# A change to a kernel

A Trainium2 kernel in raw Bass. Each change is traced through the code before it is run; then its result is given, and at the end why.

## The inputs

From the reference program:

~~~python
D_MODEL = 2048
BATCH = 1
SEQ = 256
DEPTH = 1
HEAD_DIM = 128
MOBA_HEADS = 8
MOBA_WIDTH = MOBA_HEADS * HEAD_DIM
MOBA_BLOCK = 256
MOBA_TOPK = 3
MOBA_Q_CHUNK = 16
DN_HEADS = 8
DN_WIDTH = DN_HEADS * HEAD_DIM
DN_CONV = 4
DN_CHUNK = 64
NORM_EPS = 1e-6
IN_SPLITS = (MOBA_WIDTH, MOBA_WIDTH, MOBA_WIDTH, MOBA_WIDTH,
             3 * DN_WIDTH, DN_WIDTH,
             DN_HEADS, DN_HEADS,
             D_MODEL, D_MODEL)
IN_WIDTH = sum(IN_SPLITS)
kernel_name = "moba_gated_deltanet_hybrid"
_drawn_inputs = setup_inputs
def setup_inputs(seed: int = 0) -> dict:
    key = jax.random.key(seed)
    ks = jax.random.split(key, 12)
    f32 = jnp.float32
    nrm = lambda k, shape, scale: jax.random.normal(k, shape, f32) * scale
    x = jax.random.normal(ks[0], (BATCH, SEQ, D_MODEL), f32)
    norm_gain = 1.0 + nrm(ks[1], (DEPTH, D_MODEL), 0.02)
    w_in = nrm(ks[2], (DEPTH, D_MODEL, IN_WIDTH), D_MODEL ** -0.5)
    conv_w = nrm(ks[3], (DEPTH, DN_CONV, 3 * DN_WIDTH), DN_CONV ** -0.5)
    a_log = jnp.log(jax.random.uniform(ks[4], (DEPTH, DN_HEADS), f32, 1.0, 16.0))
    dt = jnp.exp(jax.random.uniform(ks[5], (DEPTH, DN_HEADS), f32, math.log(1e-3), math.log(1e-1)))
    dt_bias = dt + jnp.log(-jnp.expm1(-dt))
    dn_norm_gain = 1.0 + nrm(ks[6], (DEPTH, HEAD_DIM), 0.02)
    w_branch_a = nrm(ks[7], (DEPTH, MOBA_WIDTH, D_MODEL), MOBA_WIDTH ** -0.5)
    w_branch_b = nrm(ks[8], (DEPTH, DN_WIDTH, D_MODEL), DN_WIDTH ** -0.5)
    w_out = nrm(ks[9], (DEPTH, D_MODEL, D_MODEL), D_MODEL ** -0.5)
    final_norm_gain = 1.0 + nrm(ks[10], (D_MODEL,), 0.02)
    return {"x": x, "norm_gain": norm_gain, "w_in": w_in, "conv_w": conv_w,
            "a_log": a_log, "dt_bias": dt_bias, "dn_norm_gain": dn_norm_gain,
            "w_branch_a": w_branch_a, "w_branch_b": w_branch_b, "w_out": w_out,
            "final_norm_gain": final_norm_gain}
def setup_inputs(seed=0):
    import zlib
    import numpy as np
    out = dict(_drawn_inputs(seed))
    spreads = {}
    factors = {'norm_gain': 4.98, 'dn_norm_gain': 8.0, 'final_norm_gain': 2.866}
    for name, (base, spread) in spreads.items():
        noise = np.random.default_rng([zlib.crc32(name.encode()), seed]).standard_normal(out[name].shape)
        drawn = base * np.exp(spread * noise) if base else spread * noise
        out[name] = __import__('jax').numpy.asarray(drawn.astype(out[name].dtype))
    for name, factor in factors.items():
        out[name] = (out[name] * factor).astype(out[name].dtype)
    return out
~~~

## The kernel

This version passes the check below. Parts that the changes do not touch are left out, as marked.

~~~python
from contextlib import ExitStack
import concourse.bass as bass
from concourse import mybir
ALU = mybir.AluOpType
ACT = mybir.ActivationFunctionType
AX_X = mybir.AxisListType.X
F32 = mybir.dt.float32
F32R = mybir.dt.float32r
P = 128
SEQ, D = 256, 2048
T = SEQ // P
KT = D // P
H = 8
W = H * P
CH = 512
OFF_A = 0
OFF_B = 4 * W
OFF_BETA = 8 * W
OFF_GATE = OFF_BETA + 2 * H
NG = 2 * D // CH
NC = D // CH
RING = 4
UK = 2
UNITS = 3 * KT // UK
SLOTS = 3 * KT
LEAD = 3
BU = H // UK
OU = KT // UK
FIRST_A = H * UNITS
FIRST_B = FIRST_A + NC * BU
FIRST_O = FIRST_B + NC * BU
LEVELS = 6
EPS = 1e-6
SCALE = float(P) ** -0.5
FAR = -1e30
C_CONV, C_G, C_CUM, C_BETA, C_REST, C_SLOPE, C_ALL = 0, 12, 14, 16, 18, 19, 20
XU = KT // UK
S_TURN, S_DEC, S_KK = 18, 20, 24
S_Y = [31, 35, 39, 43, 47, 51]
S_XY = [y + 1 for y in S_Y]
S_XT = [y - 1 for y in S_Y]
# ... lines 42 to 44 left out
M_TURN, M_QK, M_EXP, M_PT, M_PV, M_YT = 34, 37, 40, 42, 44, 47
def build(nc, x, norm_gain, w_in, conv_w, a_log, dt_bias, dn_norm_gain, w_a, w_b, w_out,
          final_gain, out):
    ctx = ExitStack()
    with ctx:
        def sb(name, shape, dt=F32):
            return ctx.enter_context(nc.sbuf_tensor(name, shape, dt))
        def sem(name):
            return ctx.enter_context(nc.semaphore(name))
# ... lines 54 to 56 left out
        xt_hi = sb("xt_hi", [P, KT, SEQ], F32R)
        xt_lo = sb("xt_lo", [P, KT, SEQ], F32R)
# ... lines 59 to 64 left out
        x_sb = gate[:, 0:NC, :, :].rearrange("p c t n -> p (c t n)").rearrange("p (t d) -> p t d", t=T)
        last = gate[:, NC + NC // 2, :, :]
        cols = sb("cols", [P, P])
        dn_gain = sb("dn_gain", [P, P])
        alog = sb("alog", [P, H])
        dtb = sb("dtb", [P, H])
        ident = sb("ident", [P, P])
# ... lines 72 to 85 left out
        half = sb("half", [P, 4])
# ... lines 87 to 89 left out
        sp = sb("sp", [P, 4, T, H])
# ... lines 91 to 98 left out
        rows = convs[:, 0:P]
# ... lines 100 to 130 left out
        pj = [ctx.enter_context(nc.psum_tensor(f"pj{i}", [P, T, CH], F32)) for i in range(2)]
        dn_ps = ctx.enter_context(nc.psum_tensor("dn_ps", [P, 2 * CH], F32))
        mo_ps = ctx.enter_context(nc.psum_tensor("mo_ps", [P, 2 * CH], F32))
        A, B = dn_ps[:, 0:CH], dn_ps[:, CH:2 * CH]
        C, E = mo_ps[:, 0:CH], mo_ps[:, CH:2 * CH]
# ... lines 136 to 138 left out
        x_landed = [sem(f"x_landed{i}") for i in range(XU)]
        first_landed, first_hi, first_lo = sem("first_landed"), sem("first_hi"), sem("first_lo")
        rows_landed, small_landed, wba_landed = sem("rows_landed"), sem("small_landed"), sem("wba_landed")
        const_made, ident_made, const_step = sem("const_made"), sem("ident_made"), sem("const_step")
        cols_turned, cols_ready = sem("cols_turned"), sem("cols_ready")
        x_turned, xt_hi_ready, xt_lo_ready = sem("x_turned"), sem("xt_hi_ready"), sem("xt_lo_ready")
        x_squared, x_squared_act, rx_mean, rx_ready = (sem(n) for n in (
# ... lines 146 to 186 left out
        def wait_chunk(eng, t, chunk, last_unit):
            if t == 0:
                eng.wait_ge(tile0_done, chunk + 1)
            else:
                eng.wait_ge(unit_used, last_unit + 1)
        def parts(number):
            spare = number - (FIRST_O + NC * OU - RING)
            if spare < 0:
                return w_hi[:, number % RING, :], w_lo[:, number % RING, :]
            cs = slice(spare % 2 * UK * CH, (spare % 2 + 1) * UK * CH)
            return tuple(m[:, :, :].rearrange("p h t -> p (h t)")[:, cs]
                         for m in ((ya_hi, ya_lo), (yb_hi, yb_lo))[spare // 2])
        @block.sync
        def _(sp):
            sp.dma_start(rows[0:96, :], conv_w.rearrange("j (b c) -> (j b) c", c=P)).then_inc(rows_landed, 16)
            sp.dma_start(rows[96:96 + KT, :], norm_gain.rearrange("(k c) -> k c", c=P)).then_inc(rows_landed, 16)
            def iteration(h, first):
                head_col = h * P if first else sp.snap(h * P)
                gate_col = OFF_GATE if first else sp.snap(h * CH + OFF_GATE)
                for j in range(UNITS):
                    slot = j % RING
                    if first:
                        for g in range(max(2 * j - 1, 0), min(2 * j + 1, XU)):
                            cs = slice(g * UK * P, (g + 1) * UK * P)
                            sp.dma_start(x_sb[:, :, cs], x[:, cs].rearrange("(t p) n -> p t n", p=P)
                                         ).then_inc(x_landed[g], 16)
                    used = None if first and j < RING else h * UNITS + j - RING + 1
                    k = (j % (KT // UK)) * UK
                    if used is not None:
                        sp.wait_ge(lo_ready, used)
                    for i in range(UK) if first and j == 0 else reversed(range(UK)):
                        r = slice((k + i) * P, (k + i + 1) * P)
                        dst = w_raw[:, slot, i * CH:(i + 1) * CH]
                        if j < UNITS // 3 * 2:
                            branch = 1 if j < UNITS // 3 else 0
                            dst = dst.rearrange("p (a n) -> p a n", a=4)
                            src = w_in[r, branch * 4 * W:(branch + 1) * 4 * W].rearrange(
                                "p (a w) -> p a w", a=4)[:, :, bass.ds(head_col, P)]
                        else:
                            src = w_in[r, bass.ds(gate_col, CH)]
                        landed = first_landed if first and j == 0 and i == 0 else w_landed[slot]
                        sp.dma_start(dst, src).then_inc(landed, 16)
                    if first and j == RING - 1:
                        sp.dma_start(wba[:, :].rearrange("p (k n) -> p k n", k=KT),
                                     w_in[:, OFF_BETA:OFF_GATE].rearrange("(k p) n -> p k n", p=P)
                                     ).then_inc(wba_landed, 16)
                        sp.dma_start(dn_gain[:, :], dn_norm_gain.rearrange("(a n) -> a n", a=1).to_broadcast([P, P])
                                     ).then_inc(small_landed, 16)
                        sp.dma_start(alog[:, :], a_log.rearrange("(a n) -> a n", a=1).to_broadcast([P, H])
                                     ).then_inc(small_landed, 16)
                        sp.dma_start(dtb[:, :], dt_bias.rearrange("(a n) -> a n", a=1).to_broadcast([P, H])
                                     ).then_inc(small_landed, 16)
            iteration(0, True)
            with sp.Fori(1, H) as h:
                iteration(h, False)
            def chunk(wmat, c, units, first_unit):
                col = c * CH if isinstance(c, int) else sp.snap(c * CH)
                for j in range(units):
                    slot = j % RING
                    sp.wait_ge(lo_ready, c * units + (first_unit + j - RING + 1))
                    for i in reversed(range(UK)):
                        k = UK * j + i
                        sp.dma_start(w_raw[:, slot, i * CH:(i + 1) * CH],
                                     wmat[k * P:(k + 1) * P, bass.ds(col, CH)]).then_inc(w_landed[slot], 16)
# ... lines 251 to 274 left out
        def _(pool):
# ... lines 276 to 306 left out
            pool.affine_select(out=far[:, P:3 * P], in_=sm[:, P:3 * P], compare_op=ALU.is_ge, fill=FAR, base=P,
                               pattern=[[-1, 2 * P]], channel_multiplier=1).then_inc(const_step, 1)
            done = 16
            for n in range(LEVELS):
                s = 2 << n
                blocks = own[:, n, :].rearrange("p (b c) -> p b c", c=s)
                pool.affine_select(out=blocks, in_=ones[:, :].rearrange("p (b c) -> p b c", c=s), compare_op=ALU.is_ge,
# ... lines 314 to 319 left out
            pool.wait_ge(const_step, done)
            pool.tensor_tensor(neg1[:, :], ident[:, :], own[:, 0, :], ALU.subtract).then_inc(const_step, 1)
            for n in range(LEVELS):
                wider = own[:, n + 1, :] if n + 1 < LEVELS else ones[:, :]
# ... lines 324 to 336 left out
            pool.wait_ge(const_step, done)
            pool.memset(half[:, 0:2], -0.5).then_inc(const_made, 1)
            def inv_sqrt(dst, src, n):
                return pool.tensor_tensor(dst, src, half[:, 0:n], ALU.pow)
            def output_norm(h):
                pool.wait_ge(o_mean, h + 1)
                inv_sqrt(ro[:, 1, :], ro[:, 0, :], T).then_inc(ro_ready, 1)
            def head(h, first):
                if not first:
                    output_norm(h - 1)
                if not first:
                    pool.wait_ge(conv_step, 12 * h)
                    pool.wait_ge(sm_ready, h)
                    pool.wait_ge(dsub_ready, 5 * h)
                    pool.wait_ge(weight_ready, h)
                row = tabs[:, bass.ds(h, 1), :]
                pool.tensor_copy(hs[:, 0:C_G], row[:, :, 0:C_G].rearrange("p a c -> p (a c)")).then_inc(taps_ready, 1)
                if first:
                    pool.wait_ge(tabs_ready, 9)
                pool.tensor_copy(hs[:, C_G:C_ALL], row[:, :, C_G:C_ALL].rearrange("p a c -> p (a c)")).then_inc(hs_ready, 1)
                pool.wait_ge(dn_z_ready, h + 1)
                pool.tensor_tensor(dn_z[:, :, :], dn_z[:, :, :],
                                   dn_gain[:, None, :].to_broadcast([P, T, P]), ALU.mult).then_inc(dn_zg_ready, 1)
                pool.wait_ge(norm_eps, h + 1)
                if not first:
                    pool.wait_ge(vb_ready, T * h)
                pool.tensor_tensor(kn[:, 3, :], kn[:, 0, :], half[:, 2:4], ALU.pow).then_inc(norm_ready, 1)
                pool.wait_ge(w_ready, h + 1)
                for n in range(LEVELS):
                    pool.tensor_tensor(mt[:, n, :], w[:, :], levels[:, n, :], ALU.mult).then_inc(mt_ready, 1)
                    pool.wait_ge(v_ready, (LEVELS + 1) * h + n + 1)
                    pool.tensor_tensor(xo[:, :], v[:, :], own[:, n, :], ALU.mult).then_inc(xo_ready, 1)
                pool.wait_ge(v_ready, (LEVELS + 1) * (h + 1))
                if not first:
                    pool.wait_ge(y1_done, h)
                for t, part in ((0, causal), (1, lower)):
                    pool.tensor_tensor(xf[:, t, :], v[:, :], part[:, :], ALU.mult).then_inc(xf_ready, 1)
            pool.wait_ge(rx_mean, 1)
            inv_sqrt(rx[:, 4:6], rx[:, 2:4], T).then_inc(rx_ready, 1)
            pool.wait_ge(tabs_pool, H)
            pool.wait_ge(tabs_ready, 3)
            pool.wait_ge(small_landed, 48)
            head(0, True)
            with pool.Fori(1, H) as h:
                head(h, False)
# ... lines 382 to 393 left out
        def _(pe):
            def keep_busy(n):
                for _ in range(n):
                    pe.transpose(pj[1][:, 1, 0:P], ident[:, :], ident[:, :])
            pe.wait_ge(ident_made, 1)
            keep_busy(10)
            pe.wait_ge(rows_landed, 32)
            pe.transpose(E[:, 0:96 + KT], rows[0:96 + KT, :], ident[0:96 + KT, 0:96 + KT]).then_inc(cols_turned, 1)
            banks = [A, B, C, E]
            def turn_x(g):
                pe.wait_ge(x_landed[g], 16)
                if g == 3:
                    pe.wait_ge(cols_ready, 1)
                if g >= 4:
                    pe.wait_ge(xt_lo_ready, 2 * (g - 3))
                for q in range(4):
                    k, t = 2 * g + q // 2, q % 2
                    mm = pe.transpose(banks[g % 4][:, q * P:(q + 1) * P], x_sb[:, t, k * P:(k + 1) * P], ident[:, :])
                mm.then_inc(x_turned, 1)
            def unit(slot, number, hi, lo, k0, bank, kt_all, free, between=None):
                pe.wait_ge(lo_ready, number + 1)
                for t in range(T):
                    if k0 == 0:
                        free(t)
                    for i in range(UK):
                        k = k0 + i
                        tok = slice(t * P, (t + 1) * P)
                        cs = slice(i * CH, (i + 1) * CH)
                        pe.matmul(bank[:, t, :], hi[:, k, tok], w_hi[:, slot, cs], start=(k == 0), stop=False)
                        pe.matmul(bank[:, t, :], hi[:, k, tok], w_lo[:, slot, cs], start=False, stop=False)
                        mm = pe.matmul(bank[:, t, :], lo[:, k, tok], w_hi[:, slot, cs], start=False,
                                       stop=(k == kt_all - 1))
                    if t == T - 1:
                        mm.then_inc(unit_used, 1)
                    elif k == kt_all - 1:
                        mm.then_inc(tile0_done, 1)
                    if between is not None:
                        between(t)
            def first_unit():
                keep_busy(4)
                turn_x(0)
                keep_busy(10)
                turn_x(1)
                keep_busy(6)
                for k in range(UK):
                    if k == 0:
                        pe.wait_ge(first_lo, 1)
                    else:
                        pe.wait_ge(lo_ready, 1)
                    pe.wait_ge(xt_lo_ready, k + 1)
                    for t in range(T):
                        tok = slice(t * P, (t + 1) * P)
                        cs = slice(k * CH, (k + 1) * CH)
                        pe.matmul(pj[0][:, t, :], xt_hi[:, k, tok], w_hi[:, 0, cs], start=(k == 0), stop=False)
                        pe.matmul(pj[0][:, t, :], xt_hi[:, k, tok], w_lo[:, 0, cs], start=False, stop=False)
                        mm = pe.matmul(pj[0][:, t, :], xt_lo[:, k, tok], w_hi[:, 0, cs], start=False, stop=False)
                mm.then_inc(unit_used, 1)
                turn_x(2)
                turn_x(3)
            def dn_step(s, h, first=False):
                if s == S_TURN:
                    pe.wait_ge(dn_nat_ready, T * h + T)
                    if not first:
                        pe.wait_ge(yb_lo_ready, h)
                    for p in range(3):
                        for t in range(T):
                            mm = pe.transpose(dn_ps[:, (p * T + t) * P:(p * T + t + 1) * P],
                                              dn_nat[:, t, p * P:(p + 1) * P], ident[:, :])
                    mm.then_inc(dn_turned, 1)
                if s == S_DEC:
                    pe.wait_ge(hs_ready, h + 1)
                    if not first:
                        pe.wait_ge(ya_ready, T * h)
                    for t in range(T):
                        mm = pe.matmul(E[:, t * P:(t + 1) * P], hs[:, C_G + t:C_G + t + 1].to_broadcast([P, P]),
                                       causal[:, :], start=True, stop=True)
                    mm.then_inc(dec_done, 1)
                if s == S_KK:
                    pe.wait_ge(convs_ready, 3 * (h + 1))
# ... lines 473 to 479 left out
                    for t in range(T):
                        mm = pe.transpose(E[:, t * P:(t + 1) * P], convs[:, t * P:(t + 1) * P], ident[:, :])
                    mm.then_inc(nat_done, 1)
                if s in S_XT:
                    pe.wait_ge(v_ready, (LEVELS + 1) * h + S_XT.index(s) + 1)
# ... lines 485 to 514 left out
            def mo_step(s, h, first=False):
                if s == M_TURN:
                    pe.wait_ge(mo_nat_ready, T * h + T)
                    pe.wait_ge(vb_ready, T * h + T)
                    for p in range(2):
                        for t in range(T):
                            mm = pe.transpose(C[:, (p * T + t) * P:(p * T + t + 1) * P],
                                              mo_nat[:, t, p * P:(p + 1) * P], ident[:, :])
                    mm.then_inc(mo_turned, 1)
                if s == M_QK:
                    pe.wait_ge(moT_ready, h + 1)
# ... lines 526 to 528 left out
                if s == M_PT:
                    pe.wait_ge(prob_ready, T * h + T)
                    for i in range(3):
                        mm = pe.transpose(C[:, i * P:(i + 1) * P], prob[:, i * P:(i + 1) * P], ident[:, :])
                    mm.then_inc(pt_done, 1)
                if s == M_PV:
                    pe.wait_ge(pt_ready, h + 1)
# ... lines 536 to 539 left out
                if s == M_YT:
                    pe.wait_ge(ya_ready, T * h + T)
                    for t in range(T):
                        mm = pe.transpose(C[:, t * P:(t + 1) * P], ya[:, t, :], ident[:, :])
                    mm.then_inc(yaT_done, 1)
            def beta_decay_inputs():
                pe.wait_ge(const_made, 1)
                pe.wait_ge(wba_hi_ready, 1)
                pe.wait_ge(wba_lo_ready, 2)
                n = 2 * H
                for k in range(KT):
                    pe.matmul(E[0:2 * n, 0:SEQ], wba_parts[:, k, :, :].rearrange("p e n -> p (e n)"), xt_hi[:, k, :],
                              start=(k == 0), stop=False)
                    mm = pe.matmul(E[0:n, 0:SEQ], wba_parts[:, k, 0, :], xt_lo[:, k, :], start=False, stop=(k == KT - 1))
                mm.then_inc(ba_done, 1)
            def beta_decay_turned():
                pe.wait_ge(baT_ready, 1)
                n = 2 * H
                for t in range(T):
                    mm = pe.matmul(C[:, t * n:(t + 1) * n], baT[:, t * P:(t + 1) * P], fold[:, :], start=True, stop=True)
                mm.then_inc(ba_turned, 1)
            def cumulate():
                pe.wait_ge(g_ready, 1)
                pe.wait_ge(beta_ready, 2)
                g = gl[:, :, :].rearrange("p t h -> p (t h)")
                pe.matmul(C[:, 64:64 + T * H], causal[:, :], g, start=True, stop=True)
                pe.matmul(C[:, 128:128 + T * H], ones[:, :], g, start=True, stop=True)
                pe.matmul(C[:, 192:192 + H], causal_flip[:, :], gl[:, 1, :], start=True, stop=True)
                pe.matmul(C[:, 256:256 + H], flip[:, :], beta[:, 1, :], start=True, stop=True).then_inc(cum_done, 1)
            def iteration(h, first):
                for j in range(1 if first else 0, UNITS):
                    c = j // (KT // UK)
                    k0 = (j % (KT // UK)) * UK
                    def free(t, c=c):
                        if c == 0:
                            if not first:
                                pe.wait_ge(gate_ready, T * h - T + t + 1)
                        if c == 1 and not first:
                            pe.wait_ge(mo_nat_ready, T * h - T + t + 1)
                        if c == 2:
                            pe.wait_ge(dn_nat_ready, T * h + t + 1)
                    if first and j < XU:
                        pe.wait_ge(xt_lo_ready, UK * j + UK)
                    def between(t, j=j):
                        s = T * j + t
                        if not first:
                            dn_step(s + SLOTS, h - 1)
                        dn_step(s, h, first)
                        mo_step(s, h, first)
                        if first and s == 2 * XU - 2:
                            beta_decay_turned()
                        if first and s == 2 * XU + 1:
                            cumulate()
                    unit(j % RING, h * UNITS + j, xt_hi, xt_lo, k0, pj[c % 2], KT, free, between)
                    if first and j + 3 < XU:
                        turn_x(j + 3)
                    if first and j == XU - 2:
                        beta_decay_inputs()
            first_unit()
# ... lines 599 to 603 left out
                    def free(t):
                        if number == 0:
                            pe.wait_ge(gate_ready, T * (H - 1) + t + 1)
                        elif number == 1:
                            pe.wait_ge(mo_nat_ready, T * H)
                        else:
                            pe.wait_ge(a_gated, T * (number - 2) + t + 1)
                    def between(t, j=j):
                        dn_step(dn + T * j + t + SLOTS, H - 1)
# ... lines 613 to 617 left out
            def turn_merged(c):
                pe.wait_ge(merged, T * c + T)
                ps = [dn_ps, mo_ps][c % 2]
                if c >= 2:
                    pe.wait_ge(mT_lo_ready, 2 * (c - 1))
                for half in range(2):
                    for q in range(4):
                        i, t = 2 * half + q // 2, q % 2
                        mm = pe.transpose(ps[:, (4 * half + q) * P:(4 * half + q + 1) * P],
                                          gate[:, NC + c, t, i * P:(i + 1) * P], ident[:, :])
                    mm.then_inc(mT_done, 1)
            for c in range(NC):
                def free(t, c=c):
                    if c < 2:
                        pe.wait_ge(a_gated, T * (c + 2) + t + 1)
                    else:
                        pe.wait_ge(b_gated, T * (c - 2) + t + 1)
# ... lines 635 to 641 left out
                def free(t, c=c):
                    if c < 2:
                        pe.wait_ge(b_gated, T * (c + 2) + t + 1)
                    else:
                        pe.wait_ge(sum_ready, T * (c - 2) + t + 1)
# ... lines 647 to 654 left out
            for t in range(T):
                pe.wait_ge(sum_ready, T * (c - 2) + t + 1)
                tok = slice(t * P, (t + 1) * P)
                for k in range(KT):
# ... lines 659 to 666 left out
                    if t == T - 1 and k % UK == UK - 1:
                        mm.then_inc(unit_used, 1)
                    elif k == KT - 1:
                        mm.then_inc(tile0_done, 1)
        @block.scalar
        def _(act):
            def split(slot, number, landed, first=False):
                act.wait_ge(w_landed[slot], landed - 16 if slot == 0 else landed)
                if not first:
                    act.wait_ge(unit_used, number - RING + 1)
                act.activation(w_hi[:, slot, :], w_raw[:, slot, :], ACT.Copy).then_inc(hi_ready, 1)
            act.wait_ge(ident_made, 1)
            act.activation(fr[:, 0, 0:1], ident[:, 0:1], ACT.Copy).then_inc(table_loaded, 1)
            act.wait_ge(cols_ready, 1)
            x_banks = [A, B, C, E]
            for g in range(XU):
                act.wait_ge(x_turned, g + 1)
                for k in (2 * g, 2 * g + 1):
                    act.activation(xt_hi[:, k, :], x_banks[g % 4][:, (k % 2) * SEQ:(k % 2 + 1) * SEQ], ACT.Copy,
                                   scale=cols[:, 96 + k:97 + k]).then_inc(xt_hi_ready, 1)
                    if k == 0:
                        act.wait_ge(first_landed, 16)
                        act.activation(w_hi[:, 0, 0:CH], w_raw[:, 0, 0:CH], ACT.Copy).then_inc(first_hi, 1)
                    if k == 1:
                        act.wait_ge(w_landed[0], 16)
                        act.activation(w_hi[:, 0, CH:], w_raw[:, 0, CH:], ACT.Copy).then_inc(hi_ready, 1)
                if g > 0:
                    split(g % RING, g, (g // RING + 1) * 32, g < RING)
            def start_stats():
                act.wait_ge(wba_landed, 16)
                act.activation(wba_parts[:, :, 0, :], wba[:, :].rearrange("p (k n) -> p k n", k=KT),
                               ACT.Copy).then_inc(wba_hi_ready, 1)
                act.activation(gate[:, NC:NC + NC // 2, :, :].rearrange("p c t n -> p (c t n)"), x_sb[:, 0, :], ACT.Square,
                               accum_out=rx[:, 0:1]).then_inc(x_squared_act, 1)
            def tables():
                act.wait_ge(ba_done, 1)
                act.activation(baT[:, :], E[0:4 * H, 0:SEQ], ACT.Copy).then_inc(baT_ready, 1)
                act.wait_ge(rx_ready, 1)
                act.wait_ge(ba_turned, 1)
                for t in range(T):
                    act.activation(ba[:, t, :], C[:, t * 2 * H:(t + 1) * 2 * H], ACT.Copy,
                                   scale=rx[:, 4 + t:5 + t]).then_inc(ba_ready, 1)
                act.wait_ge(ba_ready, T)
                act.activation(ba[:, :, 0:H], ba[:, :, 0:H], ACT.Exp, scale=-1.0).then_inc(beta_exp, 1)
                act.wait_ge(tab_step, 2)
                act.activation(sp[:, 1, :, :], sp[:, 1, :, :], ACT.Exp).then_inc(tab_act, 1)
                act.wait_ge(small_landed, 48)
                act.activation(alog[:, :], alog[:, :], ACT.Exp).then_inc(tab_act, 1)
                act.wait_ge(tab_act, 2)
                act.activation(sp[:, 2, :, :], sp[:, 1, :, :], ACT.Ln, bias=ones[:, 0:1]).then_inc(tab_act, 1)
            def dn_step(s, h, first=False):
# ... lines 718 to 730 left out
                if s == S_KK - 1:
# ... lines 732 to 735 left out
                    act.activation(convs[:, 2 * P:].rearrange("p (a n) -> p a n", n=P)[:, 0:4:3, :],
                                   conv[:, 1:3, SEQ - 1:P - 1:-1], ACT.Silu).then_inc(convs_ready, 1)
                    act.activation(convs[:, 3 * P:5 * P].rearrange("p (a n) -> p a n", n=P),
                                   conv[:, 1:3, 0:P], ACT.Silu).then_inc(convs_ready, 1)
# ... lines 740 to 808 left out
            def gates(h, t):
                wait_chunk(act, t, 3 * h + 2, UNITS * h + UNITS - 1)
                act.activation(gate[:, bass.ds(h, 1), t, :].rearrange("p a n -> p (a n)"), pj[0][:, t, :],
                               ACT.Copy, scale=rx[:, 4 + t:5 + t]).then_inc(gate_ready, 1)
            def iteration(h, first):
                for s in range(SLOTS):
                    if first and s == 2 * XU - 6:
                        start_stats()
                    if first and s == 2 * XU - 1:
                        tables()
                    if not first:
                        dn_step(s + SLOTS, h - 1)
                    dn_step(s, h, first)
                    mo_step(s, h, first)
                    if s == SLOTS - 2:
                        gates(h, 0)
                    if s == SLOTS - 1:
                        gates(h, 1)
                    n = s // 2 + LEAD
                    if s % 2 == (1 if s >= SLOTS - 2 else 0) and not (first and n < XU):
                        split(n % RING, h * UNITS + n, (h * (UNITS // RING) + n // RING + 1) * 32)
# ... lines 830 to 832 left out
            def tail_split(n):
                if n < FIRST_O + NC * OU - RING:
                    split(n % RING, n, (n // RING + 1) * 32)
                else:
                    slot = n % RING
                    act.wait_ge(w_landed[slot], (n // RING + 1) * 32 - (16 if slot == 0 else 0))
                    act.activation(parts(n)[0], w_raw[:, slot, :], ACT.Copy).then_inc(hi_ready, 1)
# ... lines 840 to 849 left out
            def merged_hi(c):
                ps = [dn_ps, mo_ps][c % 2]
                for half in range(2):
                    act.wait_ge(mT_done, 2 * c + half + 1)
                    act.activation(xt_hi[:, 4 * c + 2 * half:4 * c + 2 * half + 2, :].rearrange("p k t -> p (k t)"),
                                   ps[:, half * CH:(half + 1) * CH], ACT.Copy).then_inc(mT_hi_ready, 1)
# ... lines 856 to 859 left out
            def squares(c):
                for t in range(T):
                    act.wait_ge(sum_ready, T * c + t + 1)
                    if T * c + t >= 2:
                        act.wait_ge(f_squared, T * c + t - 1)
                    act.activation(sq[:, t, :], gate[:, c, t, :], ACT.Square,
                                   accum_out=fs[:, t, c:c + 1]).then_inc(f_squared, 1)
# ... lines 867 to 874 left out
            act.wait_ge(fr_ready, T)
            act.activation(gate[:, 0, 1, :], gate[:, 0, 1, :], ACT.Copy, scale=fr[:, 2, 1:2]).then_inc(y_act, 1)
        @block.vector
        def _(dve):
            def split(slot, number, first=False):
                dve.wait_ge(hi_ready, number + 1)
                dve.tensor_tensor(w_lo[:, slot, :], w_raw[:, slot, :], w_hi[:, slot, :].bitcast(F32),
                                  ALU.subtract).then_inc(lo_ready, 1)
            dve.wait_ge(cols_turned, 1)
            dve.tensor_copy(cols[:, 0:96 + KT], E[:, 0:96 + KT]).then_inc(cols_ready, 1)
            dve.wait_ge(cols_ready, 1)
            x_banks = [A, B, C, E]
            for g in range(XU):
                dve.wait_ge(xt_hi_ready, 2 * g + 2)
                for k in (2 * g, 2 * g + 1):
                    src = x_banks[g % 4][:, (k % 2) * SEQ:(k % 2 + 1) * SEQ]
                    dve.scalar_tensor_tensor(out=xt_lo[:, k, :], in0=src, scalar=cols[:, 96 + k:97 + k],
                                             in1=xt_hi[:, k, :].bitcast(F32), op0=ALU.mult,
                                             op1=ALU.subtract).then_inc(xt_lo_ready, 1)
                    if k < UK:
                        dve.wait_ge(*((first_hi, 1) if k == 0 else (hi_ready, 1)))
                        cs = slice(k * CH, (k + 1) * CH)
                        dve.tensor_tensor(w_lo[:, 0, cs], w_raw[:, 0, cs], w_hi[:, 0, cs].bitcast(F32),
                                          ALU.subtract).then_inc(first_lo if k == 0 else lo_ready, 1)
                if g > 0:
                    split(g % RING, g)
            def start_stats():
                dve.wait_ge(const_made, 1)
                taps = cols[:, 0:96].rearrange("p (j a h) -> p h a j", j=4, a=3)
                for a in range(3):
                    dve.tensor_copy(tabs[:, :, C_CONV + 4 * a:C_CONV + 4 * a + 4], taps[:, :, a, :]).then_inc(tabs_ready, 1)
                dve.wait_ge(wba_hi_ready, 1)
                dve.tensor_tensor(wba_parts[:, :, 1, :], wba[:, :].rearrange("p (k n) -> p k n", k=KT),
                                  wba_parts[:, :, 0, :].bitcast(F32), ALU.subtract).then_inc(wba_lo_ready, 1)
                n = 2 * H
                dve.tensor_tensor(fold[:, :], ident[0:2 * n, 0:n], ident[0:2 * n, n:2 * n], ALU.add).then_inc(wba_lo_ready, 1)
                dve.tensor_tensor_reduce(gate[:, NC + NC // 2:2 * NC, :, :].rearrange("p c t n -> p (c t n)"),
                                         x_sb[:, 1, :], x_sb[:, 1, :], 1.0, 0.0, ALU.mult,
                                         ALU.add, rx[:, 1:2]).then_inc(x_squared, 1)
                dve.wait_ge(x_squared, 1)
                dve.wait_ge(x_squared_act, 1)
                dve.tensor_scalar(rx[:, 2:4], rx[:, 0:2], 1.0 / D, EPS, ALU.mult, ALU.add).then_inc(rx_mean, 1)
            def tables():
                dve.wait_ge(ba_ready, T)
                dve.wait_ge(small_landed, 48)
                dve.tensor_tensor(sp[:, 0, :, :], ba[:, :, H:2 * H], dtb[:, None, :].to_broadcast([P, T, H]),
                                  ALU.add).then_inc(tab_step, 1)
                dve.wait_ge(tab_step, 1)
                dve.scalar_tensor_tensor(out=sp[:, 1, :, :], in0=sp[:, 0, :, :], scalar=-1.0, in1=sp[:, 0, :, :],
                                         op0=ALU.mult, op1=ALU.min).then_inc(tab_step, 1)
                dve.wait_ge(beta_exp, 1)
                dve.tensor_scalar(ba[:, :, 0:H], ba[:, :, 0:H], 1.0, None, ALU.add).then_inc(beta_ready, 1)
                dve.wait_ge(beta_ready, 1)
                dve.reciprocal(beta[:, :, :], ba[:, :, 0:H]).then_inc(beta_ready, 1)
                dve.wait_ge(tab_act, 3)
                dve.scalar_tensor_tensor(out=sp[:, 3, :, :], in0=sp[:, 0, :, :], scalar=0.0, in1=sp[:, 2, :, :],
                                         op0=ALU.max, op1=ALU.add).then_inc(tab_step, 1)
                dve.wait_ge(tab_step, 3)
                dve.scalar_tensor_tensor(out=gl[:, :, :], in0=sp[:, 3, :, :], scalar=-1.0,
                                         in1=alog[:, None, :].to_broadcast([P, T, H]), op0=ALU.mult,
                                         op1=ALU.mult).then_inc(g_ready, 1)
            def tables_cumulated():
                dve.wait_ge(cum_done, 1)
                c0 = C[:, 64:64 + T * H].rearrange("p (t h) -> p t h", t=T)
                dve.tensor_copy(cum[:, 0, :, :], c0).then_inc(cum_ready, 1)
                dve.wait_ge(cum_ready, 1)
                dve.tensor_tensor(cum[:, 1, :, :], C[:, 128:128 + T * H].rearrange("p (t h) -> p t h", t=T),
                                  cum[:, 0, :, :], ALU.subtract).then_inc(cum_ready, 1)
                dve.wait_ge(g_ready, 1)
                dve.wait_ge(cum_ready, 2)
                dve.tensor_copy(tabs[:, :, C_G:C_G + T].rearrange("p h t -> p t h"), gl[:, :, :]).then_inc(tabs_ready, 1)
                dve.tensor_copy(tabs[:, :, C_CUM], cum[:, 0, 0, :]).then_inc(tabs_ready, 1)
                dve.tensor_copy(tabs[:, :, C_CUM + 1], C[:, 192:192 + H]).then_inc(tabs_ready, 1)
                dve.tensor_copy(tabs[:, :, C_BETA], beta[:, 0, :]).then_inc(tabs_ready, 1)
                dve.tensor_copy(tabs[:, :, C_BETA + 1], C[:, 256:256 + H]).then_inc(tabs_ready, 1)
                dve.tensor_copy(tabs[:, :, C_REST], cum[:, 1, 0, :]).then_inc(tabs_ready, 1)
# ... lines 951 to 1085 left out
            def iteration(h, first):
                for s in range(SLOTS):
                    if first and s == 2 * XU - 6:
                        start_stats()
                    if first and s == 2 * XU - 1:
                        tables()
                    if first and s == 2 * XU:
                        tables_cumulated()
                    if not first:
                        dn_step(s + SLOTS, h - 1)
                    dn_step(s, h, first)
                    mo_step(s, h, first)
                    n = s // 2 + LEAD
                    if s % 2 == 0 and not (first and n < XU):
                        split(n % RING, h * UNITS + n)
# ... lines 1101 to 1103 left out
            def tail_split(n):
                if n < FIRST_O + NC * OU - RING:
                    split(n % RING, n)
                else:
                    dve.wait_ge(hi_ready, n + 1)
                    hi, lo = parts(n)
                    dve.tensor_tensor(lo, w_raw[:, n % RING, :], hi.bitcast(F32), ALU.subtract).then_inc(lo_ready, 1)
            def gate_a(c):
                for t in range(T):
                    wait_chunk(dve, t, 3 * H + c, FIRST_A + BU * c + BU - 1)
                    dve.wait_ge(sig_ready, c + 1)
                    dve.tensor_tensor(gate[:, c, t, :], gate[:, c, t, :], pj[c % 2][:, t, :], ALU.mult).then_inc(a_gated, 1)
            def gate_b(c):
                for t in range(T):
                    wait_chunk(dve, t, 3 * H + NC + c, FIRST_B + BU * c + BU - 1)
                    g = gate[:, NC + c, t, :]
                    dve.tensor_tensor(g, g, pj[c % 2][:, t, :], ALU.mult).then_inc(b_gated, 1)
                    dve.wait_ge(b_gated, T * c + t + 1)
                    dve.tensor_tensor(g, g, gate[:, c, t, :], ALU.add).then_inc(merged, 1)
# ... lines 1123 to 1129 left out
            def merged_lo(c):
                ps = [dn_ps, mo_ps][c % 2]
                for half in range(2):
                    dve.wait_ge(mT_hi_ready, 2 * c + half + 1)
                    ks = slice(4 * c + 2 * half, 4 * c + 2 * half + 2)
                    dve.tensor_tensor(xt_lo[:, ks, :].rearrange("p k t -> p (k t)"), ps[:, half * CH:(half + 1) * CH],
                                      xt_hi[:, ks, :].rearrange("p k t -> p (k t)").bitcast(F32),
                                      ALU.subtract).then_inc(mT_lo_ready, 1)
# ... lines 1138 to 1145 left out
            def residual(c, t):
                dve.wait_ge(x_again[c], 16)
                wait_chunk(dve, t, 3 * H + 2 * NC + c, FIRST_O + OU * c + OU - 1)
                g = gate[:, c, t, :]
                dve.tensor_tensor(g, g, pj[c % 2][:, t, :], ALU.add).then_inc(sum_ready, 1)
# ... lines 1151 to 1176 left out
_INS = ['x', 'norm_gain', 'w_in', 'conv_w', 'a_log', 'dt_bias', 'dn_norm_gain', 'w_branch_a', 'w_branch_b',
        'w_out', 'final_norm_gain']
def kernel(**inputs):
# ... lines 1180 to 1185 left out
    for name in _INS:
# ... lines 1187 to 1190 left out
        args.append(nc.dram_tensor(f"in_{name}_dram", a.shape, _mybir.dt.from_np(a.dtype), kind="ExternalInput").ap())
    o = nc.dram_tensor("out_dram", (SEQ, D), F32, kind="ExternalOutput").ap()
# ... lines 1193 to 1196 left out
~~~

## The check

Each version is built for the chip and then run in the instruction-level simulator with its race detector on. The run must end, and the outputs must be finite and agree with the reference within bounds. A version can fail by a data race, a semaphore race, a deadlock, NaN or inf, wrong values, a read of memory that it has not written, or a refusal by the build. The simulator fills memory that was never written with NaN and refuses most reads of bytes that still belong to an earlier tile.

## Change 1, to the kernel above

~~~diff
--- before.py
+++ after.py
@@ -139,6 +139,7 @@
         x_landed = [sem(f"x_landed{i}") for i in range(XU)]
         first_landed, first_hi, first_lo = sem("first_landed"), sem("first_hi"), sem("first_lo")
         rows_landed, small_landed, wba_landed = sem("rows_landed"), sem("small_landed"), sem("wba_landed")
+        gain_row_landed = sem("gain_row_landed")
         const_made, ident_made, const_step = sem("const_made"), sem("ident_made"), sem("const_step")
         cols_turned, cols_ready = sem("cols_turned"), sem("cols_ready")
         x_turned, xt_hi_ready, xt_lo_ready = sem("x_turned"), sem("xt_hi_ready"), sem("xt_lo_ready")
@@ -189,6 +190,9 @@
                 eng.wait_ge(tile0_done, chunk + 1)
             else:
                 eng.wait_ge(unit_used, last_unit + 1)
+        def x_bank(k):
+            bank = pj[1][:, 0, :] if k == 1 else [A, B, C, E][k // 2 % 4]
+            return bank[:, 0:SEQ] if k < 2 else bank[:, k % 2 * SEQ:(k % 2 + 1) * SEQ]
         def parts(number):
             spare = number - (FIRST_O + NC * OU - RING)
             if spare < 0:
@@ -198,18 +202,15 @@
                          for m in ((ya_hi, ya_lo), (yb_hi, yb_lo))[spare // 2])
         @block.sync
         def _(sp):
-            sp.dma_start(rows[0:96, :], conv_w.rearrange("j (b c) -> (j b) c", c=P)).then_inc(rows_landed, 16)
-            sp.dma_start(rows[96:96 + KT, :], norm_gain.rearrange("(k c) -> k c", c=P)).then_inc(rows_landed, 16)
             def iteration(h, first):
                 head_col = h * P if first else sp.snap(h * P)
                 gate_col = OFF_GATE if first else sp.snap(h * CH + OFF_GATE)
                 for j in range(UNITS):
                     slot = j % RING
-                    if first:
-                        for g in range(max(2 * j - 1, 0), min(2 * j + 1, XU)):
-                            cs = slice(g * UK * P, (g + 1) * UK * P)
-                            sp.dma_start(x_sb[:, :, cs], x[:, cs].rearrange("(t p) n -> p t n", p=P)
-                                         ).then_inc(x_landed[g], 16)
+                    if first and j < XU:
+                        cs = slice(j * UK * P, (j + 1) * UK * P)
+                        sp.dma_start(x_sb[:, :, cs], x[:, cs].rearrange("(t p) n -> p t n", p=P)
+                                     ).then_inc(x_landed[j], 16)
                     used = None if first and j < RING else h * UNITS + j - RING + 1
                     k = (j % (KT // UK)) * UK
                     if used is not None:
@@ -226,16 +227,23 @@
                             src = w_in[r, bass.ds(gate_col, CH)]
                         landed = first_landed if first and j == 0 and i == 0 else w_landed[slot]
                         sp.dma_start(dst, src).then_inc(landed, 16)
-                    if first and j == RING - 1:
+                        if first and j == 0 and i == 0:
+                            sp.dma_start(rows[96:96 + KT, :], norm_gain.rearrange("(k c) -> k c", c=P)
+                                         ).then_inc(rows_landed, 16)
+                            sp.dma_start(rows[0:96, :], conv_w.rearrange("j (b c) -> (j b) c", c=P)
+                                         ).then_inc(rows_landed, 16)
+                    if first and j == 5:
                         sp.dma_start(wba[:, :].rearrange("p (k n) -> p k n", k=KT),
                                      w_in[:, OFF_BETA:OFF_GATE].rearrange("(k p) n -> p k n", p=P)
                                      ).then_inc(wba_landed, 16)
-                        sp.dma_start(dn_gain[:, :], dn_norm_gain.rearrange("(a n) -> a n", a=1).to_broadcast([P, P])
-                                     ).then_inc(small_landed, 16)
+                    if first and j == 6:
                         sp.dma_start(alog[:, :], a_log.rearrange("(a n) -> a n", a=1).to_broadcast([P, H])
                                      ).then_inc(small_landed, 16)
                         sp.dma_start(dtb[:, :], dt_bias.rearrange("(a n) -> a n", a=1).to_broadcast([P, H])
                                      ).then_inc(small_landed, 16)
+                    if first and j == 8:
+                        sp.dma_start(dn_gain[:, :], dn_norm_gain.rearrange("(a n) -> a n", a=1).to_broadcast([P, P])
+                                     ).then_inc(gain_row_landed, 16)
             iteration(0, True)
             with sp.Fori(1, H) as h:
                 iteration(h, False)
@@ -307,6 +315,7 @@
             pool.affine_select(out=far[:, P:3 * P], in_=sm[:, P:3 * P], compare_op=ALU.is_ge, fill=FAR, base=P,
                                pattern=[[-1, 2 * P]], channel_multiplier=1).then_inc(const_step, 1)
             done = 16
+            pool.wait_ge(first_lo, 1)
             for n in range(LEVELS):
                 s = 2 << n
                 blocks = own[:, n, :].rearrange("p (b c) -> p b c", c=s)
@@ -355,6 +364,7 @@
                     pool.wait_ge(tabs_ready, 9)
                 pool.tensor_copy(hs[:, C_G:C_ALL], row[:, :, C_G:C_ALL].rearrange("p a c -> p (a c)")).then_inc(hs_ready, 1)
                 pool.wait_ge(dn_z_ready, h + 1)
+                pool.wait_ge(gain_row_landed, 16)
                 pool.tensor_tensor(dn_z[:, :, :], dn_z[:, :, :],
                                    dn_gain[:, None, :].to_broadcast([P, T, P]), ALU.mult).then_inc(dn_zg_ready, 1)
                 pool.wait_ge(norm_eps, h + 1)
@@ -375,7 +385,7 @@
             inv_sqrt(rx[:, 4:6], rx[:, 2:4], T).then_inc(rx_ready, 1)
             pool.wait_ge(tabs_pool, H)
             pool.wait_ge(tabs_ready, 3)
-            pool.wait_ge(small_landed, 48)
+            pool.wait_ge(small_landed, 32)
             head(0, True)
             with pool.Fori(1, H) as h:
                 head(h, False)
@@ -399,7 +409,6 @@
             keep_busy(10)
             pe.wait_ge(rows_landed, 32)
             pe.transpose(E[:, 0:96 + KT], rows[0:96 + KT, :], ident[0:96 + KT, 0:96 + KT]).then_inc(cols_turned, 1)
-            banks = [A, B, C, E]
             def turn_x(g):
                 pe.wait_ge(x_landed[g], 16)
                 if g == 3:
@@ -408,7 +417,7 @@
                     pe.wait_ge(xt_lo_ready, 2 * (g - 3))
                 for q in range(4):
                     k, t = 2 * g + q // 2, q % 2
-                    mm = pe.transpose(banks[g % 4][:, q * P:(q + 1) * P], x_sb[:, t, k * P:(k + 1) * P], ident[:, :])
+                    mm = pe.transpose(x_bank(k)[:, t * P:(t + 1) * P], x_sb[:, t, k * P:(k + 1) * P], ident[:, :])
                 mm.then_inc(x_turned, 1)
             def unit(slot, number, hi, lo, k0, bank, kt_all, free, between=None):
                 pe.wait_ge(lo_ready, number + 1)
@@ -434,7 +443,6 @@
                 turn_x(0)
                 keep_busy(10)
                 turn_x(1)
-                keep_busy(6)
                 for k in range(UK):
                     if k == 0:
                         pe.wait_ge(first_lo, 1)
@@ -449,7 +457,6 @@
                         mm = pe.matmul(pj[0][:, t, :], xt_lo[:, k, tok], w_hi[:, 0, cs], start=False, stop=False)
                 mm.then_inc(unit_used, 1)
                 turn_x(2)
-                turn_x(3)
             def dn_step(s, h, first=False):
                 if s == S_TURN:
                     pe.wait_ge(dn_nat_ready, T * h + T)
@@ -543,7 +550,6 @@
                         mm = pe.transpose(C[:, t * P:(t + 1) * P], ya[:, t, :], ident[:, :])
                     mm.then_inc(yaT_done, 1)
             def beta_decay_inputs():
-                pe.wait_ge(const_made, 1)
                 pe.wait_ge(wba_hi_ready, 1)
                 pe.wait_ge(wba_lo_ready, 2)
                 n = 2 * H
@@ -559,6 +565,7 @@
                     mm = pe.matmul(C[:, t * n:(t + 1) * n], baT[:, t * P:(t + 1) * P], fold[:, :], start=True, stop=True)
                 mm.then_inc(ba_turned, 1)
             def cumulate():
+                pe.wait_ge(const_made, 1)
                 pe.wait_ge(g_ready, 1)
                 pe.wait_ge(beta_ready, 2)
                 g = gl[:, :, :].rearrange("p t h -> p (t h)")
@@ -582,6 +589,8 @@
                         pe.wait_ge(xt_lo_ready, UK * j + UK)
                     def between(t, j=j):
                         s = T * j + t
+                        if first and t == 0 and j + 2 < XU:
+                            turn_x(j + 2)
                         if not first:
                             dn_step(s + SLOTS, h - 1)
                         dn_step(s, h, first)
@@ -591,8 +600,6 @@
                         if first and s == 2 * XU + 1:
                             cumulate()
                     unit(j % RING, h * UNITS + j, xt_hi, xt_lo, k0, pj[c % 2], KT, free, between)
-                    if first and j + 3 < XU:
-                        turn_x(j + 3)
                     if first and j == XU - 2:
                         beta_decay_inputs()
             first_unit()
@@ -678,11 +685,10 @@
             act.wait_ge(ident_made, 1)
             act.activation(fr[:, 0, 0:1], ident[:, 0:1], ACT.Copy).then_inc(table_loaded, 1)
             act.wait_ge(cols_ready, 1)
-            x_banks = [A, B, C, E]
             for g in range(XU):
                 act.wait_ge(x_turned, g + 1)
                 for k in (2 * g, 2 * g + 1):
-                    act.activation(xt_hi[:, k, :], x_banks[g % 4][:, (k % 2) * SEQ:(k % 2 + 1) * SEQ], ACT.Copy,
+                    act.activation(xt_hi[:, k, :], x_bank(k), ACT.Copy,
                                    scale=cols[:, 96 + k:97 + k]).then_inc(xt_hi_ready, 1)
                     if k == 0:
                         act.wait_ge(first_landed, 16)
@@ -710,7 +716,7 @@
                 act.activation(ba[:, :, 0:H], ba[:, :, 0:H], ACT.Exp, scale=-1.0).then_inc(beta_exp, 1)
                 act.wait_ge(tab_step, 2)
                 act.activation(sp[:, 1, :, :], sp[:, 1, :, :], ACT.Exp).then_inc(tab_act, 1)
-                act.wait_ge(small_landed, 48)
+                act.wait_ge(small_landed, 32)
                 act.activation(alog[:, :], alog[:, :], ACT.Exp).then_inc(tab_act, 1)
                 act.wait_ge(tab_act, 2)
                 act.activation(sp[:, 2, :, :], sp[:, 1, :, :], ACT.Ln, bias=ones[:, 0:1]).then_inc(tab_act, 1)
@@ -883,12 +889,10 @@
             dve.wait_ge(cols_turned, 1)
             dve.tensor_copy(cols[:, 0:96 + KT], E[:, 0:96 + KT]).then_inc(cols_ready, 1)
             dve.wait_ge(cols_ready, 1)
-            x_banks = [A, B, C, E]
             for g in range(XU):
-                dve.wait_ge(xt_hi_ready, 2 * g + 2)
                 for k in (2 * g, 2 * g + 1):
-                    src = x_banks[g % 4][:, (k % 2) * SEQ:(k % 2 + 1) * SEQ]
-                    dve.scalar_tensor_tensor(out=xt_lo[:, k, :], in0=src, scalar=cols[:, 96 + k:97 + k],
+                    dve.wait_ge(xt_hi_ready, k + 1 if g == 0 else 2 * g + 2)
+                    dve.scalar_tensor_tensor(out=xt_lo[:, k, :], in0=x_bank(k), scalar=cols[:, 96 + k:97 + k],
                                              in1=xt_hi[:, k, :].bitcast(F32), op0=ALU.mult,
                                              op1=ALU.subtract).then_inc(xt_lo_ready, 1)
                     if k < UK:
@@ -899,7 +903,6 @@
                 if g > 0:
                     split(g % RING, g)
             def start_stats():
-                dve.wait_ge(const_made, 1)
                 taps = cols[:, 0:96].rearrange("p (j a h) -> p h a j", j=4, a=3)
                 for a in range(3):
                     dve.tensor_copy(tabs[:, :, C_CONV + 4 * a:C_CONV + 4 * a + 4], taps[:, :, a, :]).then_inc(tabs_ready, 1)
@@ -916,7 +919,7 @@
                 dve.tensor_scalar(rx[:, 2:4], rx[:, 0:2], 1.0 / D, EPS, ALU.mult, ALU.add).then_inc(rx_mean, 1)
             def tables():
                 dve.wait_ge(ba_ready, T)
-                dve.wait_ge(small_landed, 48)
+                dve.wait_ge(small_landed, 32)
                 dve.tensor_tensor(sp[:, 0, :, :], ba[:, :, H:2 * H], dtb[:, None, :].to_broadcast([P, T, H]),
                                   ALU.add).then_inc(tab_step, 1)
                 dve.wait_ge(tab_step, 1)
@@ -934,6 +937,7 @@
                                          in1=alog[:, None, :].to_broadcast([P, T, H]), op0=ALU.mult,
                                          op1=ALU.mult).then_inc(g_ready, 1)
             def tables_cumulated():
+                dve.wait_ge(const_made, 1)
                 dve.wait_ge(cum_done, 1)
                 c0 = C[:, 64:64 + T * H].rearrange("p (t h) -> p t h", t=T)
                 dve.tensor_copy(cum[:, 0, :, :], c0).then_inc(cum_ready, 1)
~~~

### Trace

1. The hunks in order.
- New semaphore `gain_row_landed`.
- New `x_bank(k)`: k=1 maps to `pj[1][:, 0, 0:256]`, k=0 to `A[:, 0:256]`, k>=2 to half k%2 of A, B, C, E by k//2%4.
- SP: x group j is loaded at unit j. The two `rows` loads move behind the first weight half. `wba` moves to j=5, `alog` and `dtb` to j=6, `dn_gain` to j=8 on its own semaphore.
- Pool: waits for `first_lo` before the LEVELS loop, for `gain_row_landed` in `head`, and `small_landed` drops to 32.
- PE: `turn_x` writes through `x_bank`. `keep_busy(6)` and `turn_x(3)` leave `first_unit`. `const_made` moves from `beta_decay_inputs` to `cumulate`. `turn_x(j+2)` runs in `between` at t=0.
- ACT: reads `x_bank(k)`; `small_landed` 32.
- DVE: waits `xt_hi_ready` k+1 in group 0; `const_made` moves from `start_stats` to `tables_cumulated`; `small_landed` 32.

2. Is every x group turned exactly once? `first_unit` runs g=0, 1, 2. The first iteration starts at j=1, and `j + 2 < XU` with XU=8 gives j=1..5, so g=3..7. All eight are covered, and `x_turned` climbs 1..8 in that order, as ACT's `wait_ge(x_turned, g + 1)` expects.

3. Does writer layout match reader layout? For q=0..3, k=2g+q//2 and t=q%2. For g=0 the writes are A[0:128], A[128:256], then `pj[1][:,0,0:128]` and [128:256]. Readers take `x_bank(0)` and `x_bank(1)`, each 256 wide. For g=5, k=10 is B[0:256] and k=11 is B[256:512]. Writers and readers agree.

4. Does borrowing `pj[1]` collide with anything? `pj[1]` is [P, 2, 512] F32, so each t is one 2 KiB bank. `keep_busy` writes `pj[1][:, 1, 0:P]`, the other bank, while ACT and DVE read t=0. The first unit accumulates in `pj[0]`. The next write to `pj[1]` t=0 is chunk c=1 at j=8; by then PE has passed `wait_ge(xt_lo_ready, 16)` at j=7. DVE's read of k=1 ended at value 2. No overlap.

5. In group 0, DVE starts k=0 at `xt_hi_ready` 1 while ACT may be reading k=1. The Trainium skill's PSUM page makes even two simultaneous reads of one bank and quadrant a collision. Here DVE reads A and ACT reads `pj[1]` t=0: separate banks. For g=1 the wait is 4, so ACT has finished both halves of B before DVE reads it. The g>=1 value stays 2g+2. Closed.

6. Bank reuse: g=4 waits `xt_lo_ready` 2, and A's last reader is k=0 at 1. g=5 waits 4 for B, g=6 waits 6 for C, g=7 waits 8 for E. g=3 into E waits `cols_ready` 1, which the copy of `E[:, 0:96 + KT]` raises. The transposes now run inside unit j, with the `pj[0]` group open; they touch only A, B, C, E, so their bit clearing leaves `pj[0]` alone.

7. Can moving `turn_x` deadlock? Unit 1 needs `xt_lo_ready` 4 (g=1) and `lo_ready` 2 (split after g=1). Unit 2 needs 6 and 3, both from g=2. Unit 3 needs 8 and 4, from g=3, turned inside unit 1. Unit 4 needs 10 and 5: g=4 was turned in unit 2, and ACT's split 4 needs `unit_used` 1. Unit 7 needs 16 and 8: g=7 was turned in unit 5, and split 7 needs `unit_used` 4. All are earlier events.

8. Does SP supply x in time? x groups 0..3 have no wait before them. Group 4 is issued before j=4's own wait, behind program order up to j=3. Group 7 sits behind j=6's wait, `lo_ready` 3, which comes from g=2; PE asks for it in unit 5. `wba` follows j=5's wait of 2, `alog`/`dtb` follow 3, and `dn_gain` follows j=8's wait of 5, reached in the x loop. No consumer blocks those values.

9. DMA counts: `small_landed` now has two DMAs, total 32, and the three printed waits use 32. `dn_gain` has one DMA, 16, waited by Pool before its printed read. `rows_landed` still totals 32 before PE reads `rows`. Each wait takes the full total, so intermediate engine completions cannot satisfy it. `w_landed[0]` gains nothing: unit 4 reloads slot 0 only after `lo_ready` 1, which is after ACT's wait for 16.

10. Pool's `wait_ge(first_lo, 1)`: `first_lo` needs `first_hi`, group 0 turned, `cols_ready` and thus `ident_made`. If `ident_made` were raised after this wait, there would be a cycle. Its producer lies in left-out lines, so this cannot be closed fully. `done = 16` at this point shows 16 constant steps already counted, and the later `neg1` line reads `ident` with no printed `ident_made` wait. Nothing printed places the producer after the new wait.

11. What did `const_made` guard in `start_stats`? DVE there reads `cols`, `wba`, `wba_parts`, `x_sb`, `rx` and `ident`. `ident` is covered: DVE passed `cols_turned`, raised by a PE transpose after `ident_made`. It writes conv columns 0..11 of `tabs`, `wba_parts`, `fold`, the high part of `gate`, and `rx`. Pool's own writer of `tabs` (counted by `tabs_pool`) is left out; the slope column 19 is the only column no printed DVE line fills, and it is disjoint.

12. ACT reads `ones[:, 0:1]` in `tables` as bias. ACT first passes `wait_ge(rx_ready, 1)`, raised by Pool's `inv_sqrt` after all its constant building and its `const_step` waits. DVE's `tables` follows `ba_ready`, behind the same event. `inv_sqrt` reads `half[:, 0:2]`, which Pool writes just before `const_made`. Pool's instructions are no barrier between cores, per the Trainium skill's GPSIMD page, but both run elementwise on the same partitions, so each core reads its own slice.

13. `beta_decay_inputs` writes E without `const_made`. Its operands are `wba_parts`, `xt_hi`, `xt_lo`. `wba_lo_ready` 2 comes from DVE after every `xt_lo` write and every E read, and VectorE is strict FIFO. ACT's reads of E precede via `xt_hi_ready` 16. PE first reads `causal`, `ones`, `flip`, `causal_flip` in `cumulate`, which now waits `const_made`. `beta_decay_turned` reads `baT` and `fold`, guarded by `baT_ready` and the earlier `wba_lo_ready` 2; C was last read at `xt_lo_ready` 14.

14. Are later users still ordered? `cumulate` runs at s=17 and DVE's `tables_cumulated` at s=16, both before the first printed PE head step S_TURN=18, so PE and DVE know the constants before head work. Bodies of ACT and DVE `dn_step`/`mo_step` are left out; ACT has `rx_ready` from s=15.

15. Weighing: every printed wait can be met and every moved read keeps an ordering chain. The riskiest new access is the early DVE read of `x_bank(0)` beside ACT's read of `x_bank(1)`, closed by placing k=1 in `pj[1][:, 0, :]`. Residual doubt sits on the unseen place of `ident_made` and of Pool's `tabs` writes. The forecast is a pass.

Verdict before the run: it passes the check (chance of passing: 83 in 100).

### Result

The version failed with a data race.

~~~text
RaceCondition: Single-core race (core 0)
READ(half) without proper synchronization with prior op WRITE(half) which is Pool instruction #62, but this READ is only synchronized with Pool instructions through #53.
Prior Instruction I-777 :  PL Memset wait:S[const_step]>=47 out=[dt.float32@half_set:[[4, 128], [1, 2]]] mode=Const constant=3204448256  update:S[const_made]++1
Current Instruction I-779 :  PL TensorTensor wait:S[rx_mean]>=1 out=[dt.float32@rx_set+4:[[6, 128], [1, 2]]] in=[dt.float32@rx_set+2:[[6, 128], [1, 2]], dt.float32@half_set:[[4, 128], [1, 2]]] op=AluOpType.pow  update:S[rx_ready]++1
~~~

## Trying a fix

The message names two Pool instructions: #62, I-777, the memset of `half[:, 0:2]` that raises `const_made`, and I-779, the `inv_sqrt` of `rx` that reads it. The reader waits only for `rx_mean` 1 and knows Pool through #53, so Pool program order does not count as completion. Before the change, DVE's `start_stats` waited for `const_made` before raising `rx_mean`, so that wait carried the memset's completion back to Pool. Removing `dve.wait_ge(const_made, 1)` there cut the chain; step 12 wrongly relied on matching partitions. A repair must order the memset before the first `pow`. A Pool wait for `const_made` does this and leaves DVE's statistics early. Through `rx_ready` it also orders ACT's read of `ones`, and it precedes the later `half`, `levels` and `own` reads in `head`.

~~~diff
--- before.py
+++ after.py
@@ -382,4 +382,5 @@
                 for t, part in ((0, causal), (1, lower)):
                     pool.tensor_tensor(xf[:, t, :], v[:, :], part[:, :], ALU.mult).then_inc(xf_ready, 1)
+            pool.wait_ge(const_made, 1)
             pool.wait_ge(rx_mean, 1)
             inv_sqrt(rx[:, 4:6], rx[:, 2:4], T).then_inc(rx_ready, 1)
~~~

The memset raises `const_made` on completion, and its own wait for `const_step` 47 comes before it, so the new wait covers `half` and the counted constants. It cannot deadlock: the producer is earlier in Pool's stream and needs nothing from `rx_ready`. The one remaining risk is another read, likely in left-out lines, that used the removed `const_made` waits on DVE or PE before `cumulate`. A pass is expected. Chance of passing: 88 in 100.

The patched version passed the check.

The pass confirms that the Pool's wait for `const_made` orders the memset of `half` before `inv_sqrt`; the patched version was not run on a chip. It cures the fault and keeps every part of the change. That the wait also covers `half[:, 2:4]` and `levels` rests on left-out lines: their writers are not printed. A DVE wait for `const_made` just before the line that raises `rx_mean` would be another place; no run tried it.

## Why change 1 failed

The deciding rule is the race detector's, shown by the message: Pool program order does not order a write before a later Pool read. Some semaphore path or an explicit drain has to carry the write's completion to the read. Before the change that path ran through DVE, whose `start_stats` began with `dve.wait_ge(const_made, 1)` and later raised `rx_mean`.

On a chip, the Trainium skill's GPSIMD page names the hazard for a read of partitions that a different core wrote. Both operands cover 128 partitions from the tensor's start, so each core reads its own share, and a core starts the next instruction after finishing its share. By that page the checker is stricter than the chip needs here; the missing wait was not run on a chip.

The trace in hindsight. Step 12 went wrong. It found the exact pair, "`inv_sqrt` reads `half[:, 0:2]`, which Pool writes just before `const_made`", then closed it because "each core reads its own slice". That argument concerns cores on the chip. It supplies no semaphore order, and the check includes a race detector. The step did not ask what had ordered the pair before the change.

The printed code shows what was needed. `pool.wait_ge(const_step, done)` stands before the memset and cannot cover it. The Pool code also waits on its own counters elsewhere, as in `pool.wait_ge(const_step, done)` before `neg1`. The patched version does the same with `const_made`.

Step 11 asked what `const_made` guarded but looked only at DVE's own reads and writes and at Pool's writes of `tabs`, not at the Pool read downstream of `rx_mean`. Step 15's "every moved read keeps an ordering chain" overlooks `half`, whose read did not move but lost its chain.

To carry over. When a wait is moved later on one engine, list the semaphores that engine raises between the old and new places, and check whether any waiter, the original producer engine included, relied on them for that completion. For a Pool write and a later Pool read, the race detector wants a semaphore path or an explicit drain even where the GPSIMD page's different-core hazard does not apply.
